# A change to a kernel

A Trainium2 kernel in Tile for eight cores. Each change is traced through the code before it is run; then its result is given, and at the end why.

## The inputs

From the reference program:

~~~python
D_MODEL = 2048
BATCH = 1
SEQ = 256
DEPTH = 2
W_CONV = D_MODEL // 2
HEAD_DIM = 64
N_Q_HEADS = (D_MODEL // 2) // HEAD_DIM
N_KV_HEADS = N_Q_HEADS // 4
GQA_GROUP = N_Q_HEADS // N_KV_HEADS
W_ATT = N_Q_HEADS * HEAD_DIM
W_KV = N_KV_HEADS * HEAD_DIM
W_MIX = W_CONV + W_ATT
IN_SPLITS = [W_CONV, W_CONV, W_CONV, W_ATT, W_KV, W_KV, W_ATT]
W_IN = sum(IN_SPLITS)
CONV_WIDTH = 31
CONV_PAD = CONV_WIDTH // 2
WINDOW = 128
BLK = 128
NUM_BUCKETS = 32
MAX_DISTANCE = 128
PLE_DIM = 256
EPS = 1e-6
NEG = -1e30
kernel_name = "hybrid_conv_swa_parallel_encoder"
_drawn_inputs = setup_float32
def setup_float32(seed: int = 0) -> dict:
    key = jax.random.key(0)
    ks = jax.random.split(key, 16)
    f32 = jnp.float32
    nrm = lambda k, shp, s: (jax.random.normal(k, shp, f32) * s)
    return {
        "x": nrm(ks[0], (BATCH, SEQ, D_MODEL), 1.0),
        "p": nrm(ks[1], (DEPTH, BATCH, SEQ, PLE_DIM), 1.0),
        "norm_g": 1.0 + nrm(ks[2], (DEPTH, D_MODEL), 0.02),
        "w_in": nrm(ks[3], (DEPTH, D_MODEL, W_IN), D_MODEL ** -0.5),
        "conv_w": nrm(ks[4], (DEPTH, CONV_WIDTH, W_CONV), CONV_WIDTH ** -0.5),
        "conv_b": nrm(ks[5], (DEPTH, W_CONV), 0.02),
        "cln_g": 1.0 + nrm(ks[6], (DEPTH, W_CONV), 0.02),
        "cln_b": nrm(ks[7], (DEPTH, W_CONV), 0.02),
        "sink": nrm(ks[8], (DEPTH, N_Q_HEADS), 0.5),
        "rel_bias": nrm(ks[9], (NUM_BUCKETS, N_Q_HEADS), 0.5),
        "w_out": nrm(ks[10], (DEPTH, W_MIX, D_MODEL), W_MIX ** -0.5),
        "w_pe": nrm(ks[11], (DEPTH, PLE_DIM, D_MODEL), PLE_DIM ** -0.5),
        "pe_g": 1.0 + nrm(ks[12], (DEPTH, D_MODEL), 0.02),
        "w_pg": nrm(ks[13], (DEPTH, D_MODEL, D_MODEL), D_MODEL ** -0.5),
        "final_g": 1.0 + nrm(ks[14], (D_MODEL,), 0.02),
    }
def setup_float32(seed=0):
    import zlib
    import numpy as np
    out = dict(_drawn_inputs(seed))
    spreads = {}
    factors = {'norm_g': 6.237,
     'conv_b': 4.911,
     'cln_g': 8.0,
     'cln_b': 8.0,
     'sink': 8.0,
     'pe_g': 23.48,
     'final_g': 7.728}
    for name, (base, spread) in spreads.items():
        noise = np.random.default_rng([zlib.crc32(name.encode()), seed]).standard_normal(out[name].shape)
        drawn = base * np.exp(spread * noise) if base else spread * noise
        out[name] = __import__('jax').numpy.asarray(drawn.astype(out[name].dtype))
    for name, factor in factors.items():
        out[name] = (out[name] * factor).astype(out[name].dtype)
    return out
def setup_inputs():
    return {k: jnp.asarray(v).astype(jnp.bfloat16) for k, v in setup_float32(0).items()}
~~~

## The kernel

This version passes the check below. Parts that the changes do not touch are left out, as marked.

~~~python
import numpy as np
import concourse.bass as bass
from concourse import mybir
from concourse.replica_groups import get_hbm_peer
BF = mybir.dt.bfloat16
F32 = mybir.dt.float32
FH = mybir.dt.float16
ALU = mybir.AluOpType
ACT = mybir.ActivationFunctionType
AX = mybir.AxisListType
ENG = mybir.EngineType
EPS = 1e-6
TAPS = (24, 22)
NEG = -1e30
SEG_OFF = {"val": 0, "glu": 1024, "z": 2048, "q": 3072, "k": 4096, "v": 4352, "bz": 4608}
SLOT = {"glu": 0, "val": 256, "q": 512, "bz": 768, "z": 1024, "k": 1280, "v": 1344}
def input_shard_spec():
    return {}
def _bucket_table():
    rel = np.arange(512) - 255
    half, max_exact = 16, 8
    ret = (rel > 0).astype(np.int32) * half
# ... lines 23 to 32 left out
def kernel(tc, ins, outs):
    with tc.manual_schedule(engines={ENG.PE, ENG.DVE, ENG.Activation, ENG.SP, ENG.Pool}):
        _kernel(tc, ins, outs)
def _kernel(tc, ins, outs):
    nc = tc.nc
    sp = nc.sync
    V, A, P, T = nc.vector, nc.scalar, nc.gpsimd, nc.tensor
    out = outs[0]
    x, p = ins["x"], ins["p"]
    with tc.sbuf_pool(name="sb", bufs=1) as sb, tc.psum_pool(name="ps", bufs=8) as pp, \
            tc.tile_pool(name="dr", bufs=1, space=bass.MemoryType.DRAM) as dr:
        def ps(shape=(128, 512), dtype=F32):
            return pp.tile(list(shape), dtype, name="ps", tag="ps")
        def new(nm, shape, dt=F32, tag=None):
            return sb.tile(list(shape), dt, name=nm, tag=tag or nm)
        pt = new("pt", [128, 4, 256], BF)
        rng = new("rng", [16, 128], BF)
        A.dma_start(out=rng[:], in_=ins["norm_g"][0].rearrange("(k c) -> k c", c=128))
# ... lines 51 to 58 left out
        A.dma_start(out=xh[:, 1, :], in_=x[0, 128:256, bass.ds(aeven * 1024, 1024)])
        L2 = range(2)
# ... lines 61 to 78 left out
        A.activation(out=warm[:], in_=wz[:, 0:1], func=ACT.Tanh)
# ... lines 80 to 84 left out
        V.tensor_copy(out=idb[:], in_=idf[:])
# ... lines 86 to 90 left out
        def load(out_, in_, depth=None):
            d = sp.dma_start(out=out_, in_=in_)
            if depth and len(chain) >= depth:
                tc.add_manual_dep(d.ins, chain[-depth].ins.name,
                                  mybir.DependencyInfo(mybir.DependencyClass.Sync, mybir.DependencyReason.DATA),
                                  reason="bound the loads queued ahead of an exchange")
            chain.append(d)
        win = [new(f"win{l}", [128, 8, 1408], BF, tag=f"win{l}") for l in L2]
        def load_win(l, seg, parts=1, depth=None, only=None):
            w = 64 if seg in "kv" else 256
            src = ins["w_in"][l].rearrange("(k p) c -> p k c", p=128)
            cs = bass.ds(pair * w + SEG_OFF[seg], w)
            n = 8 // parts
            for i in range(parts) if only is None else [only]:
                if l == 0:
                    s_ = src[:, bass.ds(par * 8 + i * n, n), cs]
                else:
                    s_ = ins["w_in"][l].rearrange("(r j p) c -> p r j c", p=128, j=2)[:, i * n:(i + 1) * n, bass.ds(par, 1), cs]
                    s_ = s_.rearrange("p r j c -> p (r j) c")
                load(win[l][:, i * n:(i + 1) * n, SLOT[seg]:SLOT[seg] + w], s_, depth)
# ... lines 111 to 138 left out
        idh = new("idh", [128, 128], FH)
        V.tensor_copy(out=idh[:], in_=idf[:])
        idb2 = new("idb2", [128, 128], BF)
        V.tensor_scalar(out=idb2[:], in0=idf[:], scalar1=0.5, scalar2=None, op0=ALU.mult)
# ... lines 143 to 152 left out
        V.tensor_copy(out=selK[:, 64:128], in_=idb[:, 0:64])
        V.tensor_copy(out=selV[:], in_=idb[:, 64:128])
        with tc.collective(replica_groups=[list(range(8))], shared_outs=shared, sems=39) as cc:
            sems = list(cc.sems)
            def gather(dst, src, repeat="R p f -> S p R f", rearrange=None):
                s = sems.pop(0)
                inc = cc.remote_dma_broadcast_einops(dst[:], src, remote_sem=s, repeat=repeat if not rearrange else None,
                                                     rearrange=rearrange)
                cc.wait_inc(s, inc, acquire=[dst[:]])
            def swap(dst, src):
                s = sems.pop(0)
                for arm in tc.SwitchCoreId([ENG.Pool], n=128):
                    peer = get_hbm_peer(arm.pa)
                    cc.remote_dma(dst[:], src[:], remote_sem=s, pid=peer.peer_pid, routing_id=peer.peer_routing_id,
                                  dma_engine_mask=peer.peer_dma_mask)
                cc.wait_inc(s, 16, acquire=[dst[:]])
            def rsqrt_cols(nm, ssum, n, scale):
                tmp = new(nm + "_t", [128, n])
                V.tensor_scalar(out=tmp[:], in0=ssum, scalar1=scale, scalar2=EPS, op0=ALU.mult, op1=ALU.add)
                dst = new(nm, [128, n])
                P.tensor_tensor(out=dst[:], in0=tmp[:], in1=mhalf[:, 0:n], op=ALU.pow)
                return dst
            def rowcast(bc, src, ident):
                for i in range(src.shape[1]):
                    T.matmul(bc[:, 128 * i:128 * i + 128], lhsT=src[:, i:i + 1].broadcast_to([128, 128]), rhs=ident[:],
                             start=True, stop=True)
            def split2(nm, src, between=None):
                hi, lo = new(nm + "_hi", [128, 2], BF), new(nm + "_lo", [128, 2], BF)
                V.tensor_copy(out=hi[:], in_=src)
                if between:
                    between()
                V.tensor_tensor(out=lo[:], in0=src, in1=hi[:], op=ALU.subtract)
                return hi, lo
            def rowcast2(bc, terms):
                for i in L2:
                    for term in terms:
                        T.matmul(bc[:, 128 * i:128 * i + 128], lhsT=term[:, i:i + 1].broadcast_to([128, 128]), rhs=idb2[:],
                                 start=term is terms[0], stop=term is terms[1])
            def fill(dst, n):
                for _ in range(n):
                    T.matmul(dst[:], lhsT=wz[:, 0:128], rhs=wz[:, 0:dst.shape[1]], start=True, stop=True)
            rp = ps((128, 128), BF)
            T.transpose(rp[:, 0:16], rng[:], idb[0:16, 0:16])
# ... lines 196 to 199 left out
            def x_stat(t):
                junk = new(f"junk{t}", [128, 1024], BF, tag="junk")
                return A.activation(out=junk[:], in_=xh[:, t, :], func=ACT.Square, accum_out=xss[:, t:t + 1])
            x_stat(0)
            for k in range(8):
# ... lines 205 to 207 left out
                if k % 2:
                    A.activation(out=hT[:, k, :], in_=tp[:], func=ACT.Copy, scale=cng[:, k:k + 1])
                else:
                    V.tensor_scalar(out=hT[:, k, :], in0=tp[:], scalar1=cng[:, k:k + 1], scalar2=None, op0=ALU.mult)
            ccw = new("ccw", [128, 62], BF)
            cols = new("cols", [128, 16])
            ccwf = new("ccwf", [128, 62])
            diag = []
            def load_ccw():
                tp = ps((128, 64), BF)
                T.transpose(tp[:, 0:62], rcw[:], idb[0:62, 0:62])
                V.tensor_copy(out=ccw[:], in_=tp[:, 0:62])
                V.tensor_copy(out=ccwf[:], in_=tp[:, 0:62])
            def build_diag(l):
                d = new(f"diag{l}", [128, 31, 128], BF, tag="diag")
                diag.append(d)
                if l == 1:
                    act_taps(1, 0, 15)
                    return
                for a, b in ((0, 8), (8, 16), (16, 24)):
                    diag_taps(0, a, b)
            def act_taps(l, a, b):
                for k in range(a, b):
                    A.activation(out=diag[l][:, k, :], in_=idb[:], func=ACT.Copy, scale=ccwf[:, 31 * l + k:31 * l + k + 1])
            def diag_taps(l, a, b):
                V.tensor_tensor(out=diag[l][:, a:b, :], in0=idb[:].unsqueeze(1).broadcast_to([128, b - a, 128]),
                                in1=ccw[:, 31 * l + a:31 * l + b].unsqueeze(2).broadcast_to([128, b - a, 128]), op=ALU.mult)
            load_ccw()
            build_diag(0)
            gate_x = x_stat(1)
            def load_cols():
                tp = ps((128, 128), BF)
                T.transpose(tp[:], rows[:], idb[:])
                V.tensor_copy(out=cols[:], in_=tp[:, 0:16])
# ... lines 242 to 246 left out
            def side_bias():
                for hh in L2:
                    tp = ps()
                    T.matmul(tp[:], lhsT=rb[:, hh:hh + 1].broadcast_to([33, 128]), rhs=bt[:], start=True, stop=True)
                    ts = new(f"ts{hh}", [128, 512], BF)
                    A.copy(out=ts[:], in_=tp[:])
                    td = dr.tile([128, 512], BF, name=f"td{hh}")
                    tds.append((td, ts))
            def side_store(g):
                gated(lambda: [load(td[:], ts[:]) for td, ts in tds], g)
            def side_read():
                for hh in L2:
                    tt = new(f"toep{hh}", [128, 384], BF)
                    d = tds[hh][0][:]
                    sp.dma_start(out=tt[:], in_=bass.AP(tensor=d.tensor, offset=d.offset + 127, ap=[[511, 128], [1, 384]]))
                    toep.append(tt)
            def load_e():
                load(pt[:], p.rearrange("l b (t p) c -> p (l b t) c", p=128))
                load(wpe[:], ins["w_pe"].rearrange("l (k p) c -> p (l k) c", p=128)[:, :, bass.ds(pid * 256, 256)])
            def load_wo(l_, ks):
                load_sq(wout[l_], ins["w_out"][l_], ks)
            def load_wg(l_, ks):
                load_sq(wpg[l_], ins["w_pg"][l_], ks)
            def load_xo():
                load(xo[:], x[0].rearrange("(t p) c -> p t c", p=128)[:, :, bass.ds(pid * 256, 256)])
            def load_tail():
                sp.dma_start(out=pegr[:], in_=ins["pe_g"][1:2, cs256].broadcast_to([128, 256]))
                sp.dma_start(out=fgr[:], in_=ins["final_g"][cs256].unsqueeze(0).broadcast_to([128, 256]))
            wout = [new("wo0", [128, 16, 256], BF)]
            wpg = [new("wg0", [128, 16, 256], BF)]
            def load_sq(dst, src, order, depth=3):
                for k in order:
                    load(dst[:, k:k + 4, :],
                         src.rearrange("(k p) c -> p k c", p=128)[:, k:k + 4, bass.ds(pid * 256, 256)], depth)
            def gated(fn, inst):
                n = len(chain)
                fn()
                tc.add_manual_dep(chain[n].ins, inst.ins.name,
                                  mybir.DependencyInfo(mybir.DependencyClass.Sync, mybir.DependencyReason.DATA),
                                  reason="keep the DMA queues free for exchanges")
            eT = new("eT", [128, 4, 256], F32)
            pT = new("pT", [128, 4, 256], BF, tag="junk")
# ... lines 289 to 291 left out
            def load_h():
                tp = ps((128, 512), BF)
                for j in L2:
                    for t in L2:
                        T.transpose(tp[:, 256 * j + 128 * t:256 * j + 128 * t + 128], xo[:, t, 128 * j:128 * j + 128], idb[:])
                A.copy(out=h[:].rearrange("p j c -> p (j c)"), in_=tp[:])
            def e_tr(tp, a, b):
                for i in range(a, b):
                    for t in L2:
                        T.transpose(tp[:, 256 * i + 128 * t:256 * i + 128 * t + 128],
                                    pt[:, 2 * (i // 2) + t, 128 * (i % 2):128 * (i % 2) + 128], idb[:])
            est = new("est", [128, 4])
            def e_mm():
                ep = [ps(), ps()]
                for j in L2:
                    for k in L2:
                        T.matmul(ep[0][:, 256 * j:256 * j + 256], lhsT=wpe[:, k, 128 * j:128 * j + 128],
                                 rhs=pT[:, k, :], start=k == 0, stop=k == 1)
                for t in L2:
                    for k in L2:
                        T.matmul(ep[1][:, 256 * t:256 * t + 256], lhsT=pT[:, 2 + k, 128 * t:128 * t + 128],
                                 rhs=wpe[:, 2 + k, :], start=k == 0, stop=k == 1)
                return ep
            def e_out(ep):
                v3 = [e_[:].rearrange("p (j c) -> p j c", j=2) for e_ in ep]
                A.activation(out=esq[:, 0:2, :], in_=v3[0], func=ACT.Square)
                for t in L2:
                    A.activation(out=esq[:, 2 + t, :], in_=ep[1][:, 256 * t:256 * t + 256], func=ACT.Square,
                                 accum_out=est[:, 2 + t:3 + t])
            def e_copy(ep):
                for i, e_ in enumerate(ep):
                    V.tensor_copy(out=eT[:, 2 * i:2 * i + 2, :], in_=e_[:].rearrange("p (j c) -> p j c", j=2))
            def e_stat(estp):
                for t in L2:
                    for j in L2:
                        T.matmul(estp[:, t:t + 1], lhsT=esq[:, j, 128 * t:128 * t + 128],
                                 rhs=onesb[:], start=j == 0, stop=j == 1)
            def e_send(estp):
                g = V.tensor_copy(out=est[:, 0:2], in_=estp)
                gather(est_all, est[:])
                gated(lambda: load_wg(0, (12,)), g)
            def e_rstd(c):
                ess, est_ = new(f"ess{c}", [128, 2]), new(f"est_{c}", [128, 2])
                o = slice(2 * c, 2 * c + 2)
                V.tensor_reduce(out=ess[:], in_=est_all[:, :, o].rearrange("p r f -> p f r"), axis=AX.X, op=ALU.add)
                V.tensor_scalar(out=est_[:], in0=ess[:], scalar1=1.0 / 2048, scalar2=EPS, op0=ALU.mult, op1=ALU.add)
                P.tensor_tensor(out=re[:, o], in0=est_[:], in1=mhalf[:, 0:2], op=ALU.pow)
            pegh = new("pegh", [128, 256])
            def e_scale0(ebc):
                for j in L2:
                    V.scalar_tensor_tensor(out=eh[:, j, :], in0=eT[:, j, :], scalar=cols[:, 6 + j:7 + j],
                                           in1=ebc[:], op0=ALU.mult, op1=ALU.mult)
            def e_scale1():
                V.tensor_scalar(out=pegh[:], in0=pegr[:], scalar1=0.5, scalar2=None, op0=ALU.mult)
                for t in L2:
                    V.scalar_tensor_tensor(out=eh[:, 2 + t, :], in0=eT[:, 2 + t, :], scalar=re[:, 2 + t:3 + t],
                                           in1=pegh[:], op0=ALU.mult, op1=ALU.mult)
            rx = None
            for l in L2:
                def rhs(k, t):
                    if l == 0:
                        return hT[:, k, :]
                    return he[t][:, k, :]
                TS = [None] if l == 0 else [0, 1]
                def part(acc, base, o, t):
                    dst = acc[:, base:base + 256] if t is None else acc[:, base + 128 * t:base + 128 * t + 128]
                    for k in range(8):
                        T.matmul(dst, lhsT=win[l][:, k, o:o + 128], rhs=rhs(k, t), start=k == 0, stop=k == 7)
                def pair_part(acc, s):
                    for t in TS:
                        for c in L2:
                            part(acc, 256 * c, SLOT[s] + 128 * c, t)
                def own(acc):
                    return acc[:, bass.ds(vpar * 256, 256)]
                def theirs(acc):
                    return acc[:, bass.ds(apar, 256)]
                def tile_(nm, dt=F32, w=256, tag=None):
                    return new(nm + str(l), [128, w], dt, tag=tag or nm)
                def msum(nm, acc, recv):
                    s_ = tile_(nm + "m")
                    V.tensor_tensor(out=s_[:], in0=acc, in1=recv, op=ALU.add)
                    return s_
                def mscale(nm, s_, dt=F32, scale=None):
                    o = tile_(nm, dt)
                    if scale is None:
                        V.tensor_tensor(out=o[:], in0=s_[:], in1=rh[:], op=ALU.mult)
                    else:
                        V.scalar_tensor_tensor(out=o[:], in0=s_[:], scalar=scale, in1=rh[:], op0=ALU.mult, op1=ALU.mult)
                    return o
                gl, vl = ps(), ps()
                st1 = [new(f"st1{l}{i}", [128, 256], FH, tag=f"st1{i}") for i in L2]
                st2 = new(f"st2{l}", [128, 2, 256], F32, tag="st2")
                rh = tile_("rh")
                def half_rstd():
                    rbc = ps((128, 256))
                    rowcast2(rbc, split2(f"rx{l}", rx[:, 0:2]))
                    A.copy(out=rh[:], in_=rbc[:])
                if l == 0:
                    side_bias()
                    gated(lambda: load_win(0, "q", 2, None, 0), gate_x)
                    swap(xsr, xss)
                    for k in range(8):
                        for c in L2:
                            T.matmul(gl[:, 256 * c:256 * c + 256], lhsT=win[0][:, k, SLOT["glu"] + 128 * c:SLOT["glu"] + 128 * c + 128],
                                     rhs=hT[:, k, :], start=k + c == 0, stop=k + c == 8)
                    g = A.copy(out=st1[0][:], in_=theirs(gl))
                    swap(xr1[l][0], st1[0])
                    gated(lambda: load_win(0, "q", 2, None, 1), g)
                    act_taps(0, 27, 31)
                    pair_part(vl, "val")
                    xs2 = new("xs2", [128, 2])
                    V.tensor_tensor(out=xs2[:], in0=xss[:], in1=xsr[:], op=ALU.add)
                    rx = rsqrt_cols("rx", xs2[:], 2, 1.0 / 2048)
                    g = A.copy(out=st1[1][:], in_=theirs(vl))
                    swap(xr1[l][1], st1[1])
                    side_store(g)
                    load_win(0, "z", 2)
                    side_read()
                    kv, qq_ = ps((128, 256)), ps()
                    part(kv, 0, SLOT["k"], None)
                    half_rstd()
                    A.copy(out=st2[:, 0, :], in_=kv[:])
                    for k in range(8):
                        for c in L2:
                            T.matmul(qq_[:, 256 * c:256 * c + 256], lhsT=win[0][:, k, SLOT["q"] + 128 * c:SLOT["q"] + 128 * c + 128],
                                     rhs=hT[:, k, :], start=k + c == 0, stop=k + c == 8)
                else:
                    def by_k(acc, s_, t, ks):
                        for k in ks:
                            for c in L2:
                                o = SLOT[s_] + 128 * c
                                T.matmul(acc[:, 256 * c + 128 * t:256 * c + 128 * t + 128], lhsT=win[1][:, k, o:o + 128],
                                         rhs=he[t][:, k, :], start=k + c + t == 0, stop=k + c + t == 9)
# ... lines 425 to 430 left out
                    hss = new("hss", [128, 2])
                    V.tensor_reduce(out=hss[:], in_=hst[:].rearrange("p r f -> p f r"), axis=AX.X, op=ALU.add)
                    rx = rsqrt_cols("rx1", hss[:], 2, 1.0 / 2048)
                    diag_taps(1, 23, 31)
                    by_k(gl, "glu", 1, range(8))
                    g = A.copy(out=st1[0][:], in_=theirs(gl))
                    swap(xr1[l][0], st1[0])
                    gated(lambda: load_win(1, "q", 2, 3, 1), g)
                    by_k(vl, "val", 1, range(8))
                    g = A.copy(out=st1[1][:], in_=theirs(vl))
                    swap(xr1[l][1], st1[1])
                    w1 = new("w1", [128, 32, 256], BF, tag="win0")
                    wout.append(w1[:, 0:16, :])
                    wpg.append(w1[:, 16:32, :])
                    gated(lambda: (load_win(1, "z", 2, 3), load_wo(1, (0,))), g)
                    half_rstd()
                    for t in L2:
                        part(kv, 0, SLOT["k"], t)
                    A.copy(out=st2[:, 0, :], in_=kv[:])
                    for ks in (range(4), range(4, 8)):
                        for t in L2:
# ... lines 452 to 456 left out
                vhm = msum("vh", own(vl), xr1[l][1][:])
                gt = tile_("gt")
                A.activation(out=gt[:], in_=gh[:], func=ACT.Tanh)
                gate_w1 = A.copy(out=st2[:, 1, :], in_=theirs(qq_))
                swap(xr2[l], st2)
                vh = mscale("vh", vhm)
                V.scalar_tensor_tensor(out=apad[:, 15:271], in0=gt[:], scalar=1.0, in1=vh[:], op0=ALU.add, op1=ALU.mult)
                if l == 1:
                    gated(lambda: (load_win(1, "bz", 2, 3), load_wo(1, (4, 8))), gate_w1)
                else:
                    gated(lambda: (load_e(), load_win(0, "bz", 2, 3), load_wo(0, (0,))), gate_w1)
                    load_cols()
                    V.tensor_scalar(out=halfg[:], in0=cols[:, 2:6], scalar1=0.5, scalar2=None, op0=ALU.mult)
                    V.tensor_copy(out=sinkf[:], in_=sink[:])
                cb = cols[:, l:l + 1]
                cps = [ps((128, 128)), ps((128, 128))]
                zl = ps()
                def conv(t, a, b):
                    for k in range(a, b):
                        T.matmul(cps[t][:], lhsT=diag[l][:, k, :],
                                 rhs=apad[:, k + 128 * t:k + 128 * t + 128], start=k == 0, stop=k == 30 and t == 0)
                acc, acc16 = tile_("acc", F32, 128), tile_("acc16", FH, 128)
                def taps(a, b):
                    for k in range(a, b):
                        src, w = apad[:, k + 128:k + 256], ccwf[:, 31 * l + k:31 * l + k + 1]
                        if k == TAPS[l]:
                            V.tensor_scalar(out=acc[:], in0=src, scalar1=w, scalar2=None, op0=ALU.mult)
                        else:
                            V.scalar_tensor_tensor(out=(acc16 if k == 30 else acc)[:], in0=src, scalar=w, in1=acc[:],
                                                   op0=ALU.mult, op1=ALU.add)
                y16, ysq = tile_("y16", FH), tile_("ysq", BF)
                lp = ps((128, 16))
                def y_stats(t):
                    o = slice(128 * t, 128 * t + 128)
                    A.activation(out=y16[:, o], in_=cps[t][:], func=ACT.Identity, bias=cb)
                    A.activation(out=ysq[:, o], in_=cps[t][:], func=ACT.Square, bias=cb)
                def y_mm(t):
                    o = slice(128 * t, 128 * t + 128)
                    T.matmul(lp[:, t:t + 1], lhsT=y16[:, o], rhs=onesk[:], start=True, stop=True)
                    T.matmul(lp[:, 2 + t:3 + t], lhsT=ysq[:, o], rhs=onesk[:], start=True, stop=True)
                conv(0, 0, 31)
                y_stats(0)
                conv(1, 0, 12)
                taps(TAPS[l], 28)
                kvbm = msum("kvb", kv[:], xr2[l][:, 0, :])
                taps(28, 29)
                kvb = mscale("kvb", kvbm, FH, 2.0)
                taps(29, 30)
                qbm = msum("qb", own(qq_), xr2[l][:, 1, :])
                taps(30, 31)
                qb_ = mscale("qb", qbm, FH, 0.25)
                kp, vp = ps((128, 256)), ps((128, 128))
                T.matmul(kp[:], lhsT=selK[:], rhs=kvb[:], start=True, stop=True)
                for kb in L2:
                    T.matmul(vp[:, 64 * kb:64 * kb + 64], lhsT=kvb[:, 128 * kb:128 * kb + 128], rhs=selV[:],
                             start=True, stop=True)
                kz, vz = tile_("kz", FH), tile_("vz", FH, 128)
                A.copy(out=kz[:], in_=kp[:])
                A.copy(out=vz[:], in_=vp[:])
                y_mm(0)
                conv(1, 12, TAPS[l])
                T.matmul(cps[1][:], lhsT=idh[:], rhs=acc16[:], start=False, stop=True)
                y_stats(1)
                sc = [ps(), ps()]
                def scores(hh):
                    for qq in L2:
                        o = sc[hh][:, 256 * qq:256 * qq + 256]
                        T.matmul(o, lhsT=qb_[64 * hh:64 * hh + 64, 128 * qq:128 * qq + 128],
                                 rhs=(kz if hh else kvb)[64 * hh:64 * hh + 64, :], start=True, stop=True)
                e = new(f"e{l}", [128, 4, 256], FH, tag="e")
                den, nm, es = tile_("den", F32, 4), tile_("nm", F32, 4), tile_("es", F32, 4)
                mx, ns = tile_("mx", F32, 4), tile_("ns", F32, 4)
                sb_ = new(f"sb{l}", [128, 4, 256], F32, tag="scb")
                def rowmax(hh, between=None):
                    for qq in L2:
                        i = 2 * hh + qq
                        V.tensor_tensor_reduce(out=sb_[:, i, :], in0=sc[hh][:, 256 * qq:256 * qq + 256],
                                               in1=toep[hh][:, 128 * (1 - qq):128 * (1 - qq) + 256], scale=1.0,
                                               scalar=sinkf[:, 2 * l + hh:2 * l + hh + 1], op0=ALU.add, op1=ALU.max,
                                               accum_out=mx[:, i:i + 1])
                    if between:
                        between()
                    V.tensor_scalar(out=nm[:, 2 * hh:2 * hh + 2], in0=mx[:, 2 * hh:2 * hh + 2], scalar1=-1.0, scalar2=None,
                                    op0=ALU.mult)
                    V.tensor_scalar(out=ns[:, 2 * hh:2 * hh + 2], in0=mx[:, 2 * hh:2 * hh + 2], scalar1=-1.0,
                                    scalar2=sinkf[:, 2 * l + hh:2 * l + hh + 1], op0=ALU.mult, op1=ALU.add)
                def exps(hh):
                    for qq in L2:
                        i = 2 * hh + qq
                        A.activation(out=e[:, i, :], in_=sb_[:, i, :], func=ACT.Exp,
                                     bias=nm[:, i:i + 1], accum_out=den[:, i:i + 1])
                    if hh:
                        A.activation(out=es[:], in_=ns[:], func=ACT.Exp)
                def send_half(nm_, acc, dst):
                    st = tile_(nm_, FH)
                    g = A.copy(out=st[:], in_=theirs(acc))
                    swap(dst, st)
                    return g
                scores(0)
                if l == 0:
                    ptp = ps((128, 1024), BF)
                    e_tr(ptp, 0, 2)
                y_mm(1)
                lst = tile_("lst", F32, 4)
                gate_lst = V.tensor_copy(out=lst[:], in_=lp[:, 0:4])
                gather(lst_all[l], lst[:])
                rowmax(0)
                if l == 0:
                    gated(lambda: load_wo(0, (4, 8, 12)), gate_lst)
                    e_tr(ptp, 2, 4)
                    A.copy(out=pT[:].rearrange("p i c -> p (i c)"), in_=ptp[:])
                else:
                    gated(lambda: (load_wo(1, (12,)), load_wg(1, (0,))), gate_lst)
                scores(1)
                pair_part(zl, "z")
                exps(0)
                ls, rm = tile_("ls", F32, 4), tile_("rm", FH, 4)
                m2, var, var2 = tile_("m2", F32, 2), tile_("var", F32, 2), tile_("var2", F32, 2)
                V.tensor_reduce(out=ls[:], in_=lst_all[l][:].rearrange("p r f -> p f r"), axis=AX.X, op=ALU.add)
                V.tensor_tensor(out=m2[:], in0=ls[:, 0:2], in1=ls[:, 0:2], op=ALU.mult)
                V.tensor_tensor(out=var[:], in0=ls[:, 2:4], in1=m2[:], op=ALU.subtract)
                V.tensor_scalar(out=var2[:], in0=var[:], scalar1=0.0, scalar2=EPS, op0=ALU.max, op1=ALU.add)
                P.tensor_tensor(out=rm[:, 0:2], in0=var2[:], in1=mhalf[:, 0:2], op=ALU.pow)
                g3 = send_half("st3", zl, xr3[l])
                gated(lambda: load_wg(1, (4, 8)) if l else (load_xo(), load_wg(0, (0, 4))), g3)
                rowmax(1, lambda: V.tensor_tensor(out=rm[:, 2:4], in0=ls[:, 0:2], in1=rm[:, 0:2], op=ALU.mult))
                exps(1)
                bl, lbc = ps(), ps()
                bzp = [(c, t) for t in TS for c in L2]
                bzm = [(c, t, k) for c, t in bzp for k in range(8)]
                for i, (c, t, k) in enumerate(bzm):
                    if i == (8 if l else 4):
                        rowcast(lbc, rm, idh)
                    o, w = SLOT["bz"] + 128 * c, 256 if t is None else 128
                    T.matmul(bl[:, 256 * c + 128 * (t or 0):256 * c + 128 * (t or 0) + w], lhsT=win[l][:, k, o:o + 128],
                             rhs=rhs(k, t), start=k == 0, stop=k == 7)
                t1, t2, th, uh = tile_("t1", tag="ghm"), tile_("t2", FH, tag="vhm"), tile_("lnt", FH, tag="gt"), tile_("uh", FH, tag="gh")
                uz, ya, yb = tile_("uz", FH, tag="vh"), tile_("ya", FH), tile_("yb", FH)
                hg, hb = halfg[:, l:l + 1], halfg[:, 2 + l:3 + l]
                prT = new(f"prT{l}", [128, 2, 512], FH, tag="prT")
                tpe = ps((128, 1024), FH)
                for kb in L2:
                    for i in range(4):
                        T.transpose(tpe[:, 512 * kb + 128 * i:512 * kb + 128 * i + 128], e[:, i, 128 * kb:128 * kb + 128], idh[:])
                V.tensor_tensor(out=t1[:], in0=y16[:], in1=lbc[:, 0:256], op=ALU.mult)
                V.tensor_tensor(out=t2[:], in0=t1[:], in1=lbc[:, 256:512], op=ALU.subtract)
                zhm = msum("zh", own(zl), xr3[l][:])
                V.tensor_scalar(out=uh[:], in0=t2[:], scalar1=hg, scalar2=hb, op0=ALU.mult, op1=ALU.add)
                g4 = send_half("st4", bl, xr4[l])
                if l == 0:
                    gated(lambda: load_wg(0, (8,)), g4)
                A.activation(out=th[:], in_=uh[:], func=ACT.Tanh)
                dt_, rc4 = tile_("dt", F32, 4), tile_("rc4", FH, 4)
                V.tensor_tensor(out=dt_[:], in0=den[:], in1=es[:], op=ALU.add)
                zh = mscale("zh", zhm, FH)
                zt = tile_("zt", FH)
                A.activation(out=zt[:], in_=zh[:], func=ACT.Tanh)
                A.copy(out=prT[:, 0, :], in_=tpe[:, 0:512])
                A.copy(out=prT[:, 1, :], in_=tpe[:, 512:1024])
                with nc.allow_low_precision(reason="operand of an fp16 product"):
                    V.reciprocal(out=rc4[:], in_=dt_[:])
                V.tensor_tensor(out=uz[:], in0=uh[:], in1=zh[:], op=ALU.mult)
                ua = tile_("ua", FH)
                V.scalar_tensor_tensor(out=ua[:], in0=th[:], scalar=1.0, in1=uz[:], op0=ALU.add, op1=ALU.mult)
                bhm = msum("bh", own(bl), xr4[l][:])
                def ya_out(t):
                    o = slice(128 * t, 128 * t + 128)
                    V.scalar_tensor_tensor(out=ya[:, o], in0=zt[:, o], scalar=1.0, in1=ua[:, o], op0=ALU.add, op1=ALU.mult)
                    gather(mixA[l][t], ya[:, o])
                ya_out(0)
                bh = mscale("bh", bhm, FH)
                bth = tile_("bt", FH)
                A.activation(out=bth[:], in_=bh[:], func=ACT.Tanh)
                ya_out(1)
                pv, recb = ps((128, 256)), ps((128, 256))
                for hh in L2:
                    for qq in L2:
                        i = 2 * hh + qq
                        T.matmul(recb[64 * hh:64 * hh + 64, 128 * qq:128 * qq + 128],
                                 lhsT=rc4[:, i:i + 1].broadcast_to([128, 64]), rhs=idh[:], start=True, stop=True)
                if l == 0:
                    ep = e_mm()
                else:
                    fill(pv, 4)
                for hh in L2:
                    for kb in L2:
                        T.matmul(pv[64 * hh:64 * hh + 64, :], lhsT=vz[:, 64 * kb:64 * kb + 64],
                                 rhs=prT[:, kb, 256 * hh:256 * hh + 256], start=kb == 0, stop=kb == 1)
                bhr, pb = tile_("bhr", FH, tag="bhm"), tile_("pb", FH)
                V.tensor_tensor(out=bhr[:], in0=bh[:], in1=recb[:], op=ALU.mult)
                V.tensor_tensor(out=pb[:], in0=pv[:], in1=bhr[:], op=ALU.mult)
                for t in L2:
                    o = slice(128 * t, 128 * t + 128)
                    gy = V.scalar_tensor_tensor(out=yb[:, o], in0=bth[:, o], scalar=1.0, in1=pb[:, o], op0=ALU.add, op1=ALU.mult)
                    gather(mixB[l][t], yb[:, o])
                if l:
                    gated(lambda: load_wg(1, (12,)), gy)
                    e_scale1()
                if l == 0:
                    e_out(ep)
                    load_h()
                    build_diag(1)
                wo = [[ps((128, 128)) for j in L2] for t in L2]
                hm16 = [[new(f"hm16{l}{t}{j}", [128, 128], FH, tag=f"hm16{t}{j}") for j in L2] for t in L2]
                hme = [new(f"hme{l}{t}", [128, 2, 128], F32, tag=f"hme{t}") for t in L2]
                fill(wo[0][0], 6 if l else 8)
                def wo_mm(half, t, j):
                    for k in range(8):
                        T.matmul(wo[t][j][:], lhsT=wout[l][:, 8 * half + k, 128 * j:128 * j + 128],
                                 rhs=(mixB if half else mixA)[l][t][:, k, :], start=half + k == 0, stop=half + k == 8)
                for half, t, j in ((0, 0, 0), (0, 0, 1), (0, 1, 0), (1, 0, 0), (1, 0, 1), (0, 1, 1), (1, 1, 0), (1, 1, 1)):
                    wo_mm(half, t, j)
                    if l == 0 and (half, t, j) == (0, 0, 0):
                        estp = ps((128, 2))
                        e_stat(estp[:])
                        e_send(estp[:])
                        e_copy(ep)
                    if half:
                        o = slice(128 * t, 128 * t + 128)
                        last = V.tensor_tensor(out=hm16[t][j][:], in0=wo[t][j][:], in1=h[:, j, o], op=ALU.add)
                        gather(hma[l][t][j], hm16[t][j][:])
                        if l == 0 and (t, j) == (0, 0):
                            e_rstd(0)
                if l == 0:
                    gated(lambda: (load_win(1, "glu", 2, 3), load_win(1, "val", 2, 3, 0)), last)
                    def hme_out(t, j):
                        V.tensor_tensor(out=hme[t][:, j, :], in0=wo[t][j][:], in1=h[:, j, 128 * t:128 * t + 128], op=ALU.add)
                    re_terms = split2("re", re[:, 0:2], lambda: hme_out(0, 0))
                    for t, j in ((0, 1), (1, 0), (1, 1)):
                        hme_out(t, j)
                sqs = [new(f"sq{l}{t}", [128, 2, 128], BF, tag=f"sq{t}") for t in L2]
                stp = ps((128, 2))
                def stat_mm(t):
                    for j in L2:
                        T.matmul(stp[:, t:t + 1], lhsT=sqs[t][:, j, :], rhs=onesb[:], start=j == 0, stop=j == 1)
                def stat1(t):
                    stat_mm(t)
                    if t == 1:
                        hs = new("hs", [128, 2])
                        V.tensor_copy(out=hs[:], in_=stp[:])
                        gather(hst, hs[:])
                def gate(t, done):
                    o = slice(128 * t, 128 * t + 128)
                    wgs = [ps((128, 128)), ps((128, 128))]
                    th = new(f"gth{l}{t}", [128, 2, 128], F32, tag=f"gth0{t}")
                    ge = new(f"ge{l}{t}", [128, 2, 128], F32, tag=f"ge0{t}")
                    for j in L2:
# ... lines 704 to 710 left out
                    for j in L2:
                        for r in range(8):
                            T.matmul(wgs[j][:], lhsT=wpg[l][:, 2 * r + 1, 128 * j:128 * j + 128], rhs=hma[l][t][1][:, r, :],
                                     start=False, stop=r == 7)
                        A.activation(out=th[:, j, :], in_=wgs[j][:], func=ACT.Tanh, scale=0.5)
                    def mul_e(j):
                        V.scalar_tensor_tensor(out=ge[:, j, :], in0=th[:, j, :], scalar=1.0, in1=eh[:, j, o], op0=ALU.add,
                                               op1=ALU.mult)
                    def add_h(j):
                        V.tensor_tensor(out=h[:, j, o], in0=ge[:, j, :], in1=hme[t][:, j, :], op=ALU.add)
                    mul_e(0)
                    add_h(0)
# ... lines 723 to 725 left out
                    done(t, 1)
                    A.activation(out=sqs[t][:], in_=h[:, :, o], func=ACT.Square)
                if l == 0:
                    pays = [new(f"pay{t}", [128, 4, 2, 128], FH) for t in L2]
                    def payload(t, j):
                        src = h[:, j:j + 1, 128 * t:128 * t + 128].broadcast_to([128, 4, 128])
                        if j == 0:
                            A.activation(out=pays[t][:, :, j, :], in_=src, func=ACT.Copy, scale=cols[:, 10:11])
                        else:
                            g = V.tensor_scalar(out=pays[t][:, :, j, :], in0=src, scalar1=cols[:, 11:12], scalar2=None,
                                                op0=ALU.mult)
                        if j == 1:
                            gather(he[t], pays[t][:].rearrange("p a j c -> p (a j) c"), rearrange="R p S f -> S p R f")
                            if t == 0:
                                gated(lambda: (load_win(1, "val", 2, 3, 1), load_tail()), g)
                            else:
                                gated(lambda: (load_win(1, "k", 1, 3), load_win(1, "v", 1, 3), load_win(1, "q", 2, 3, 0)), g)
                    gate(0, payload)
                    e_rstd(1)
# ... lines 745 to 754 left out
                def residual():
                    for t in L2:
                        tp = ps((128, 256), FH)
                        for j in L2:
                            T.transpose(tp[:, 128 * j:128 * j + 128], hm16[t][j][:], idh[:])
                        V.tensor_tensor(out=hme[t][:].rearrange("p j c -> p (j c)"), in0=tp[:], in1=eh[:, 2 + t, :], op=ALU.add)
                def finish_r(t):
                    fsc, tmp, rf = new(f"fsc{t}", [128, 16]), new(f"rft{t}", [128, 1]), new(f"rf{t}", [128, 1])
                    V.tensor_scalar(out=fsc[:], in0=fst[t][:].rearrange("p r f -> p (r f)"), scalar1=1.0 / 2048, scalar2=EPS,
                                    op0=ALU.mult, op1=ALU.add, accum_out=tmp[:])
                    yield
                    P.tensor_tensor(out=rf[:], in0=tmp[:], in1=mhalf[:, 0:1], op=ALU.pow)
                    rfs.append(rf)
                    yield
                def finish_o(t, a, c):
                    o = slice(1024 * a, 1024 * a + 1024)
                    dst = ots[t][:, o].rearrange("p (r j f) -> p r j f", r=4, j=2)[:, :, c, :]
                    src = fin[t][c][:, 4 * a:4 * a + 4, :]
                    if a and (t == 0 or c == 0):
                        A.activation(out=dst, in_=src, func=ACT.Copy, scale=rfs[t][:, 0:1])
                    else:
                        V.tensor_scalar(out=dst, in0=src, scalar1=rfs[t][:, 0:1], scalar2=None, op0=ALU.mult)
                    if c:
                        (A if a else sp).dma_start(out=out[0, 128 * t:128 * t + 128, o], in_=ots[t][:, o])
                def finish(t):
                    for a, c in ((0, 0), (1, 0), (0, 1), (1, 1)):
                        finish_o(t, a, c)
                def gate_mm(t, jin, wgs, c):
                    for r in range(8):
                        T.matmul(wgs[c][:], lhsT=hma[l][t][jin][:, r, :], rhs=wpg[l][:, 2 * r + jin, 128 * c:128 * c + 128],
                                 start=r + jin == 0, stop=r + jin == 8)
                for t in L2:
# ... lines 787 to 791 left out
                    for c in L2:
                        gate_mm(t, 1, wgs, c)
                    ca, cb_ = slice(0, 128), slice(128, 256)
                    def mul_e(o):
                        V.tensor_tensor(out=ge[t][:, o], in0=gth[t][:, o], in1=eh[:, 2 + t, o], op=ALU.mult)
                    def add_h(c, o):
                        V.tensor_tensor(out=ht[t][:, o], in0=ge[t][:, o], in1=hme[t][:, c, :], op=ALU.add)
                    def scale_g(o):
                        V.tensor_tensor(out=fbs[t][:, o], in0=ht[t][:, o], in1=fgr[:, o], op=ALU.mult)
                    for c, o in enumerate((ca, cb_)):
                        A.activation(out=gth[t][:, o], in_=wgs[c][:], func=ACT.Tanh, scale=0.5)
                    mul_e(ca)
                    add_h(0, ca)
                    mul_e(cb_)
                    fin_r = finish_r(0) if t else None
                    if t:
                        next(fin_r)
# ... lines 809 to 814 left out
                    for c, o in enumerate((ca, cb_)):
                        A.activation(out=esq[:, t, o], in_=ht[t][:, o], func=ACT.Square, accum_out=fs[t][:, c:c + 1])
                    gather(fst[t], fs[t][:])
                    gather(fin[t][1], fbs[t][:, cb_])
# ... lines 819 to 822 left out
~~~

## The check

Each version is built for the chip and then run in the instruction-level simulator with its race detector on. The run must end, and the outputs must be finite and agree with the reference within bounds. A version can fail by a data race, a semaphore race, a deadlock, NaN or inf, wrong values, a read of memory that it has not written, or a refusal by the build. The simulator fills memory that was never written with NaN and refuses most reads of bytes that still belong to an earlier tile. Tile gives a tile its slot at its first write; tiles of one tag take their slots in the order in which the code first writes them, while other ready work may be reordered; a deadlock over slots is found when the kernel is built.

## Change 1, to the kernel above

~~~diff
--- before.py
+++ after.py
@@ -527,7 +527,7 @@
                 den, nm, es = tile_("den", F32, 4), tile_("nm", F32, 4), tile_("es", F32, 4)
                 mx, ns = tile_("mx", F32, 4), tile_("ns", F32, 4)
                 sb_ = new(f"sb{l}", [128, 4, 256], F32, tag="scb")
-                def rowmax(hh, between=None):
+                def rowmax(hh, between=None, mid=None):
                     for qq in L2:
                         i = 2 * hh + qq
                         V.tensor_tensor_reduce(out=sb_[:, i, :], in0=sc[hh][:, 256 * qq:256 * qq + 256],
@@ -538,6 +538,8 @@
                         between()
                     V.tensor_scalar(out=nm[:, 2 * hh:2 * hh + 2], in0=mx[:, 2 * hh:2 * hh + 2], scalar1=-1.0, scalar2=None,
                                     op0=ALU.mult)
+                    if mid:
+                        mid()
                     V.tensor_scalar(out=ns[:, 2 * hh:2 * hh + 2], in0=mx[:, 2 * hh:2 * hh + 2], scalar1=-1.0,
                                     scalar2=sinkf[:, 2 * l + hh:2 * l + hh + 1], op0=ALU.mult, op1=ALU.add)
                 def exps(hh):
@@ -545,8 +547,17 @@
                         i = 2 * hh + qq
                         A.activation(out=e[:, i, :], in_=sb_[:, i, :], func=ACT.Exp,
                                      bias=nm[:, i:i + 1], accum_out=den[:, i:i + 1])
-                    if hh:
-                        A.activation(out=es[:], in_=ns[:], func=ACT.Exp)
+                    A.activation(out=es[:, 2 * hh:2 * hh + 2], in_=ns[:, 2 * hh:2 * hh + 2], func=ACT.Exp)
+                dt_, rc4, dg = tile_("dt", F32, 4), tile_("rc4", F32, 4), new(f"dg{l}", [128, 4, 128], FH, tag="dg")
+                def e_den(hh):
+                    o = slice(2 * hh, 2 * hh + 2)
+                    V.tensor_tensor(out=dt_[:, o], in0=den[:, o], in1=es[:, o], op=ALU.add)
+                def e_rec(hh):
+                    o = slice(2 * hh, 2 * hh + 2)
+                    V.reciprocal(out=rc4[:, o], in_=dt_[:, o])
+                def e_diag(hh):
+                    for i in (2 * hh, 2 * hh + 1):
+                        V.tensor_scalar(out=dg[:, i, :], in0=idh[:], scalar1=rc4[:, i:i + 1], scalar2=None, op0=ALU.mult)
                 def send_half(nm_, acc, dst):
                     st = tile_(nm_, FH)
                     g = A.copy(out=st[:], in_=theirs(acc))
@@ -579,7 +590,9 @@
                 P.tensor_tensor(out=rm[:, 0:2], in0=var2[:], in1=mhalf[:, 0:2], op=ALU.pow)
                 g3 = send_half("st3", zl, xr3[l])
                 gated(lambda: load_wg(1, (4, 8)) if l else (load_xo(), load_wg(0, (0, 4))), g3)
-                rowmax(1, lambda: V.tensor_tensor(out=rm[:, 2:4], in0=ls[:, 0:2], in1=rm[:, 0:2], op=ALU.mult))
+                rowmax(1, lambda: (V.tensor_tensor(out=rm[:, 2:4], in0=ls[:, 0:2], in1=rm[:, 0:2], op=ALU.mult), e_den(0)),
+                       lambda: e_rec(0))
+                e_diag(0)
                 exps(1)
                 bl, lbc = ps(), ps()
                 bzp = [(c, t) for t in TS for c in L2]
@@ -594,27 +607,30 @@
                 uz, ya, yb = tile_("uz", FH, tag="vh"), tile_("ya", FH), tile_("yb", FH)
                 hg, hb = halfg[:, l:l + 1], halfg[:, 2 + l:3 + l]
                 prT = new(f"prT{l}", [128, 2, 512], FH, tag="prT")
-                tpe = ps((128, 1024), FH)
-                for kb in L2:
-                    for i in range(4):
-                        T.transpose(tpe[:, 512 * kb + 128 * i:512 * kb + 128 * i + 128], e[:, i, 128 * kb:128 * kb + 128], idh[:])
+                tpe = [ps(), ps()]
+                for hh in L2:
+                    for kb in L2:
+                        for i in (2 * hh, 2 * hh + 1):
+                            T.matmul(tpe[kb][:, 128 * i:128 * i + 128], lhsT=e[:, i, 128 * kb:128 * kb + 128], rhs=dg[:, i, :],
+                                     start=True, stop=True)
                 V.tensor_tensor(out=t1[:], in0=y16[:], in1=lbc[:, 0:256], op=ALU.mult)
                 V.tensor_tensor(out=t2[:], in0=t1[:], in1=lbc[:, 256:512], op=ALU.subtract)
+                e_den(1)
                 zhm = msum("zh", own(zl), xr3[l][:])
+                e_rec(1)
                 V.tensor_scalar(out=uh[:], in0=t2[:], scalar1=hg, scalar2=hb, op0=ALU.mult, op1=ALU.add)
+                e_diag(1)
+                if l == 1:
+                    A.activation(out=th[:], in_=uh[:], func=ACT.Tanh)
                 g4 = send_half("st4", bl, xr4[l])
                 if l == 0:
                     gated(lambda: load_wg(0, (8,)), g4)
-                A.activation(out=th[:], in_=uh[:], func=ACT.Tanh)
-                dt_, rc4 = tile_("dt", F32, 4), tile_("rc4", FH, 4)
-                V.tensor_tensor(out=dt_[:], in0=den[:], in1=es[:], op=ALU.add)
+                    A.activation(out=th[:], in_=uh[:], func=ACT.Tanh)
                 zh = mscale("zh", zhm, FH)
                 zt = tile_("zt", FH)
                 A.activation(out=zt[:], in_=zh[:], func=ACT.Tanh)
-                A.copy(out=prT[:, 0, :], in_=tpe[:, 0:512])
-                A.copy(out=prT[:, 1, :], in_=tpe[:, 512:1024])
-                with nc.allow_low_precision(reason="operand of an fp16 product"):
-                    V.reciprocal(out=rc4[:], in_=dt_[:])
+                for kb in L2:
+                    A.copy(out=prT[:, kb, :], in_=tpe[kb][:])
                 V.tensor_tensor(out=uz[:], in0=uh[:], in1=zh[:], op=ALU.mult)
                 ua = tile_("ua", FH)
                 V.scalar_tensor_tensor(out=ua[:], in0=th[:], scalar=1.0, in1=uz[:], op0=ALU.add, op1=ALU.mult)
@@ -628,12 +644,7 @@
                 bth = tile_("bt", FH)
                 A.activation(out=bth[:], in_=bh[:], func=ACT.Tanh)
                 ya_out(1)
-                pv, recb = ps((128, 256)), ps((128, 256))
-                for hh in L2:
-                    for qq in L2:
-                        i = 2 * hh + qq
-                        T.matmul(recb[64 * hh:64 * hh + 64, 128 * qq:128 * qq + 128],
-                                 lhsT=rc4[:, i:i + 1].broadcast_to([128, 64]), rhs=idh[:], start=True, stop=True)
+                pv = ps((128, 256))
                 if l == 0:
                     ep = e_mm()
                 else:
@@ -642,9 +653,8 @@
                     for kb in L2:
                         T.matmul(pv[64 * hh:64 * hh + 64, :], lhsT=vz[:, 64 * kb:64 * kb + 64],
                                  rhs=prT[:, kb, 256 * hh:256 * hh + 256], start=kb == 0, stop=kb == 1)
-                bhr, pb = tile_("bhr", FH, tag="bhm"), tile_("pb", FH)
-                V.tensor_tensor(out=bhr[:], in0=bh[:], in1=recb[:], op=ALU.mult)
-                V.tensor_tensor(out=pb[:], in0=pv[:], in1=bhr[:], op=ALU.mult)
+                pb = tile_("pb", FH)
+                V.tensor_tensor(out=pb[:], in0=pv[:], in1=bh[:], op=ALU.mult)
                 for t in L2:
                     o = slice(128 * t, 128 * t + 128)
                     gy = V.scalar_tensor_tensor(out=yb[:, o], in0=bth[:, o], scalar=1.0, in1=pb[:, o], op0=ALU.add, op1=ALU.mult)
~~~

### Trace

1. The diff, in order.
 - `rowmax` gains `mid`, called between the `nm` and `ns` writes.
 - `exps` writes `es` in halves `[:, 2*hh:2*hh+2]`, for both values of hh.
 - `dt_` and `rc4` move up; `rc4` becomes F32. `dg{l}` is new: [128,4,128] FH, tag "dg". `e_den`, `e_rec` and `e_diag` work on column pairs.
 - `rowmax(1)` carries `e_den(0)` and `e_rec(0)`; `e_diag(0)` follows.
 - `tpe` becomes two F32 banks written by matmuls against `dg` instead of one FH bank of transposes.
 - `e_den(1)`, `e_rec(1)`, `e_diag(1)` are placed among t2, zhm and uh; the `th` tanh goes ahead of `send_half("st4", ...)` when l is 1.
 - The `prT` copies read `tpe[kb]`; the FH reciprocal is removed.
 - `recb`, its four matmuls and `bhr` are removed; `pb` becomes `pv * bh`.

2. Is the algebra kept? Formerly `recb[64*hh.., 128*qq + q]` held rc4[q, i], from a broadcast column times the identity, and it multiplied pv column by column. Now `lhsT=e[:, i, 128*kb:...]`, `rhs=dg[:, i, :]` gives out[key, q'] = sum over q of e[q, key]·dg[q, q']. Since `dg[:, i, :]` is `idh` with row q scaled by rc4[q, i], out is e[q', key]·rc4[q', i]. Column placement: i=0 lands at 0..127, i=2 at 256..383, i=3 at 384..511. `prT[:, kb, 256*hh:256*hh+256]` with i = 2hh+qq reads 256hh+128qq = 128i. The factor on each output column is the same one as before, applied once.

3. Could the fp16 values lose range? `mx` is a maximum that includes the sink through `scalar=sinkf`. So either some exponential is 1 or es is 1, and the denominator lies between about 1 and 257. Thus rc4 is roughly 0.0039 to 1, normal in fp16 when written to `dg`. The products accumulate in F32 PSUM and are rounded to FH in `prT`. A probability below the normal fp16 range has an absolute error near 1e-7, negligible in a sum of 256 terms. The reciprocal is now F32 to F32, so dropping `allow_low_precision` leaves no narrow output in that instruction.

4. Are all halves written before being read? `rowmax(0)` writes nm[:,0:2] and ns[:,0:2]; `exps(0)` writes den columns 0, 1 and es[:,0:2], reading only ns[:,0:2]. `e_den(0)` then reads den[:,0:2] and es[:,0:2], both written by `exps(0)` earlier in the code. `e_rec(0)` reads dt_[:,0:2]; `e_diag(0)` reads rc4 columns 0 and 1. For hh=1, `exps(1)` fills den 2, 3 and es[:,2:4]; `e_den(1)` comes after it. The tpe matmuls precede `e_diag(1)` only if it is written later in the code, which needs checking.

5. That check is serious: the loop `for hh in L2: for kb in L2: for i in (2*hh, 2*hh+1)` for hh=1 reads `dg[:, 2, :]` and `dg[:, 3, :]`, while `e_diag(1)` appears in the code below the loop, after `V.tensor_scalar(out=uh[:], ...)`. Tracking follows the code's order: a read traced before its write has no producer to wait for. The instructions on PE for hh=1 are therefore traced with only `e_diag(0)` (i=0, 1) behind them.

6. Step 4's list held for den, es, dt_ and rc4, but not for dg. Running l=0: `dg0` gets its slot at `e_diag(0)`, which writes bytes 0..511 of its 1024 bytes per partition. The PE sequence is then hh=0, kb=0, i=0, 1; hh=0, kb=1, i=0, 1; hh=1, kb=0, i=2. That last matmul takes `rhs=dg[:, 2, :]`, bytes 512..767. The only line that writes them is `e_diag(1)`, further down. Can other ready work be reordered to rescue it? The recorded relation is write-after-read: `e_diag(1)` must follow the matmuls. So the order is fixed the wrong way round on every schedule. Tag "dg" is used by no other printed tile, so nothing else fills those bytes under that name.

7. What does the read return? In layer 0, the bytes are not written by this tile, and the simulator has either NaN there or another owner's bytes. A NaN rhs would give NaN in `tpe[0][:, 256:384]`, then in `prT`, `pv` and `pb`. In layer 1, `dg1` takes the "dg" slot; bytes 512..1023 still hold layer 0's `e_diag(1)` result, which belongs to the earlier tile, so the same read is faulty again. The first event is the unwritten read in layer 0; NaN downstream is its consequence.

8. Remaining places: PSUM slots. `tpe` goes from one bank to two and `recb` goes away. At the first write of `tpe[1]`, the tiles whose accessors are still ahead in the code are zl, bl, lbc and tpe[0]; sc[1] was consumed by `rowmax(1)`. Five of eight slots, so no slot cycle. Each [128,512] F32 tile is 2048 bytes, one bank, which matches the Trainium skill's PSUM page on one matmul output per bank. Each matmul there is its own group with `start=True, stop=True`, so clearing the bank's bits costs earlier columns nothing.

9. Operands: `pb` has one PSUM input (`pv`) and an SBUF `bh`, within the skill's limit of one PSUM tensor input for VectorE. `e_diag` takes FH `idh` and an F32 [128,1] column, legal for a pointer scalar. `dg` adds 1024 bytes per partition; the total cannot be formed from the printed lines.

10. Exchanges: for l=1, `th` on ScalarE waits for uh, hence for xr3, before the st4 copy. The st3 sends precede this on every core, so no mutual wait arises. With `recb` removed, `rc4` is read only by `e_diag`, and `bh` has its writer before both the tanh and `pb`. These places hold.

11. Weighing: the certain fault is the hh=1 matmul reading `dg[:, 2:4, :]` ahead of its only writer, met in layer 0 on all schedules. NaN is the alternative name for the same event if only the value is noticed. The forecast is a failure by a read of memory never written.

Verdict before the run: it reads memory that it has not written, or goes out of bounds (chance of passing: 4 in 100).

### Result

The version read memory that it had not written, or went out of bounds.

~~~text
concourse.bass_interp.WorkerFailure: Worker process crashed during simulation: 1 (exit code 1), 2 (exit code 1), 3 (exit code 1), 4 (exit code 1), 5 (exit code 1), 6 (exit code 1), 7 (exit code 1)
Worker 1 raised RuntimeError: Attempt to read data for sbuf tensor dg0_1046 (id: 129) accessed memory that's uninitialized
(The other workers' errors are in this exception's `raised`, and on stderr.)
~~~

## Trying a fix

Step 6 found it. The message's `dg0_1046` is the tile `dg0` of layer 0, reported by worker 1; `1046` and id 129 name the tensor, not an offset. The repair must trace the `hh=1` matmuls after `e_diag(1)`, leaving the early `hh=0` half where it is.

~~~diff
--- before.py
+++ after.py
@@ -609,9 +609,10 @@
                 prT = new(f"prT{l}", [128, 2, 512], FH, tag="prT")
                 tpe = [ps(), ps()]
-                for hh in L2:
+                def prob_mm(hh):
                     for kb in L2:
                         for i in (2 * hh, 2 * hh + 1):
                             T.matmul(tpe[kb][:, 128 * i:128 * i + 128], lhsT=e[:, i, 128 * kb:128 * kb + 128], rhs=dg[:, i, :],
                                      start=True, stop=True)
+                prob_mm(0)
                 V.tensor_tensor(out=t1[:], in0=y16[:], in1=lbc[:, 0:256], op=ALU.mult)
                 V.tensor_tensor(out=t2[:], in0=t1[:], in1=lbc[:, 256:512], op=ALU.subtract)
@@ -621,4 +622,5 @@
                 V.tensor_scalar(out=uh[:], in0=t2[:], scalar1=hg, scalar2=hb, op0=ALU.mult, op1=ALU.add)
                 e_diag(1)
+                prob_mm(1)
                 if l == 1:
                     A.activation(out=th[:], in_=uh[:], func=ACT.Tanh)
~~~

Each half of `dg` is now written before its matmuls are traced, so they wait for VectorE, and the `prT` copies still follow all eight matmuls. No tile or byte is added, and five PSUM slots remain the count at `tpe[1]`. PE has no other printed work between the two places, so no new cycle is seen. What remains is a second fault hidden by the first, in rounding or the layer 1 order of `th`; neither looks likely. Chance of passing: 90 in 100.

The patched version passed the check.

The patched version passes, so the run confirms that the unwritten read is gone and that no second fault shows behind it; it was not run on a chip. The patch cures the fault: both halves of `dg` are written above the matmuls that read them. It gives up no part of the change, since `prob_mm(0)` keeps its place above `e_diag(1)`. The printed code shows no other place to mend.

## Why change 1 failed

Tile takes dependencies from the order in which the code issues accesses, so a read issued above its only writer has no producer. The rule comes from the code's order and the check's stated refusal of unwritten reads. Before the change the loop read `idh` and all of `e`, both written above it.

A chip would be harmed as well: the probabilities in columns 256 to 511 of both `tpe` tiles would be wrong (not run).

The trace in hindsight. The forecast was right. Step 5 decided it by setting the hh=1 matmuls against the later `e_diag(1)`; step 6 named the first bytes read, 512 to 767 of 1024 per partition, and step 7 the whole unwritten half, 512 to 1023.

Step 8's "Five of eight slots" is right: its list names zl, bl, lbc and `tpe[0]`, and the fifth is `tpe[1]` itself.

The result settles step 7's doubt: the first event is the refused read in layer 0, before any NaN is reported. The patched version builds and runs with two `tpe` tiles, so step 8's slots and step 9's space hold there.

To carry over. When a change splits a producer into halves issued at different places, check that each read of a half, in a consumer loop over all halves too, stands below that half's write, since Tile orders accesses as the code issues them.
